# A change to a kernel

A Trainium2 kernel in Tile for eight cores. Each change is traced through the code before it is run; then its result is given, and at the end why.

## The inputs

From the reference program:

~~~python
D_MODEL = 1024
BATCH = 1
SEQ = 1024
DEPTH = 2
GRID_W = 64
CTX_LEN = 256
N_MIXERS = 4
ATT_HEADS = 8
ATT_DK = 64
ATT_DV = 2 * ATT_DK
ATT_QK_WIDTH = ATT_HEADS * 2 * ATT_DK
ATT_WIDTH = ATT_HEADS * ATT_DV
Q_BLOCK = 128
ROPE_BASE = 10000.0
CONF_WIDTH = D_MODEL
CONF_KW = 31
SC_WIDTH = D_MODEL
SC_KW = 3
POOL_WIDTH = D_MODEL
POOL_WINDOWS = (2, 4, 8, 16)
POOL_GROUP = POOL_WIDTH // len(POOL_WINDOWS)
DEEPNORM_ALPHA = (2 * DEPTH) ** 0.25
DEEPNORM_BETA = (8 * DEPTH) ** -0.25
LN_EPS = 1e-5
kernel_name = "hybrid_interleaved_diffusion_block"
_drawn_inputs = setup_float32
def setup_float32(seed: int = 0) -> dict:
    key = jax.random.key(0)
    ks = iter(jax.random.split(key, 64))
    nrm = lambda shape, s: jax.random.normal(next(ks), shape, jnp.float32) * s
    nA, nB, nC, nD = (_layers_of_kind(k) for k in range(N_MIXERS))
    D = D_MODEL
    return {
        "x": nrm((BATCH, SEQ, D), 1.0),
        "c": nrm((BATCH, D), 1.0),
        "ctx": nrm((BATCH, CTX_LEN, D), 1.0),
        "c_ctx": nrm((D,), 1.0),
        "mod_w": nrm((DEPTH, D, 3 * D), D ** -0.5),
        "mod_b": nrm((DEPTH, 3 * D), 0.02),
        "ln_g": 1.0 + nrm((DEPTH, D), 0.05),
        "ln_b": nrm((DEPTH, D), 0.02),
        "attn_w_in": nrm((nA, D, 2 * ATT_QK_WIDTH + 2 * ATT_WIDTH), D ** -0.5),
        "attn_w_out": nrm((nA, ATT_WIDTH, D), ATT_WIDTH ** -0.5 * DEEPNORM_BETA),
        "attn_lambda_q1": nrm((nA, ATT_DK), 0.1),
        "attn_lambda_k1": nrm((nA, ATT_DK), 0.1),
        "attn_lambda_q2": nrm((nA, ATT_DK), 0.1),
        "attn_lambda_k2": nrm((nA, ATT_DK), 0.1),
        "attn_subln_g": 1.0 + nrm((nA, ATT_DV), 0.05),
        "conf_w_in": nrm((nB, D, 3 * CONF_WIDTH), D ** -0.5),
        "conf_dw_w": nrm((nB, CONF_KW, CONF_WIDTH), CONF_KW ** -0.5),
        "conf_dw_b": nrm((nB, CONF_WIDTH), 0.02),
        "conf_ln_g": 1.0 + nrm((nB, CONF_WIDTH), 0.05),
        "conf_ln_b": nrm((nB, CONF_WIDTH), 0.02),
        "conf_w_out": nrm((nB, CONF_WIDTH, D), CONF_WIDTH ** -0.5 * DEEPNORM_BETA),
        "sc_w_in": nrm((nC, D, 4 * SC_WIDTH), D ** -0.5),
        "sc_conv_w": nrm((nC, SC_KW, SC_WIDTH), SC_KW ** -0.5),
        "sc_w_out": nrm((nC, SC_WIDTH, D), SC_WIDTH ** -0.5 * DEEPNORM_BETA),
        "pool_w_in": nrm((nD, D, 2 * POOL_WIDTH), D ** -0.5),
        "pool_w_group": nrm((nD, len(POOL_WINDOWS), POOL_GROUP, POOL_GROUP), POOL_GROUP ** -0.5),
        "pool_scale": 1.0 + nrm((nD, POOL_WIDTH), 0.1),
        "pool_w_out": nrm((nD, POOL_WIDTH, D), POOL_WIDTH ** -0.5 * DEEPNORM_BETA),
    }
def setup_float32(seed=0):
    import zlib
    import numpy as np
    out = dict(_drawn_inputs(seed))
    spreads = {}
    factors = {'mod_b': 5.643,
     'attn_lambda_q1': 200.0,
     'attn_lambda_q2': 45.952,
     'attn_lambda_k2': 23.464,
     'attn_subln_g': 8.0,
     'conf_dw_b': 8.0,
     'conf_ln_g': 8.0,
     'conf_ln_b': 29.984}
    for name, (base, spread) in spreads.items():
        noise = np.random.default_rng([zlib.crc32(name.encode()), seed]).standard_normal(out[name].shape)
        drawn = base * np.exp(spread * noise) if base else spread * noise
        out[name] = __import__('jax').numpy.asarray(drawn.astype(out[name].dtype))
    for name, factor in factors.items():
        out[name] = (out[name] * factor).astype(out[name].dtype)
    return out
def setup_inputs():
    return {k: jnp.asarray(v).astype(jnp.bfloat16) for k, v in setup_float32(0).items()}
~~~

## The kernel

This version passes the check below. Parts that the changes do not touch are left out, as marked.

~~~python
import math
import numpy as np
import ml_dtypes
import concourse.bass as bass
from concourse import mybir
from concourse.masks import make_identity
from concourse.libnrt import logical_to_physical_core_id, get_dma_mask_from_physical
BF = mybir.dt.bfloat16
F32 = mybir.dt.float32
AF = mybir.ActivationFunctionType
OP = mybir.AluOpType
AX = mybir.AxisListType
G = [list(range(8))]
W8 = ("core_a", "core_b", "hbm")
ALPHA = math.sqrt(2.0)
EPS = 1e-5
LR_LO, LR_HI = math.exp(-60.0), math.exp(60.0)
NSUM = 2048
def input_shard_spec():
    return {
        "x": (None, W8, None),
        "ctx": (None, W8, None),
        "c": (None, W8),
        "c_ctx": (W8,),
        "mod_w": (None, W8, None),
        "conf_dw_w": (None, None, W8),
        "conf_dw_b": (None, W8),
    }
def _consts():
# ... lines 30 to 34 left out
    ang = np.concatenate([ar, ar, ac, ac], -1).astype(np.float32)
    cos = np.concatenate([np.cos(ang).T] * 2, 0)
    sin = np.concatenate([np.sin(ang).T] * 2, 0)
    rm = np.zeros((128, 128), np.float32)
# ... lines 39 to 50 left out
    cb = np.concatenate([rm, e4, msk, sel], 1).astype(bf)
    return cb, cos.astype(bf), sin.astype(bf)
def kernel(tc, ins, outs):
    nc = tc.nc
# ... lines 55 to 60 left out
    with tc.sbuf_pool(name="sb", bufs=1) as sb, tc.sbuf_pool(name="wk", bufs=2) as wk, \
            tc.psum_pool(name="ps", bufs=1) as pp, \
            tc.manual_schedule(engines={mybir.EngineType.PE, mybir.EngineType.DVE, mybir.EngineType.Activation}):
        def S(shape, dt, name, tag=None):
            return sb.tile(shape, dt, name=name, tag=tag or name)
        def big():
            return pp.tile([128, 1024], F32, name="big", tag="big", bufs=2)
        def av(name):
            return pp.tile([128, 512], F32, name=name, tag="av", bufs=3)
        pre = [True]
        def misc(shape, dt):
            if pre[0]:
                return pp.tile(shape, dt, name="avm", tag="av", bufs=3)
            return pp.tile(shape, dt, name="misc", tag="misc", bufs=1)
# ... lines 75 to 87 left out
        ld(out=co[:], in_=ins["ctx"][0])
        ld(out=mbr[:], in_=ins["mod_b"].rearrange("l (i p) -> (l i) p", p=128))
        wact = S([1, 1], F32, "wact")
        nc.scalar.activation(wact[:], warm[0:1, 0:1], AF.Tanh)
        ident_t = S([128, 128], BF, "ident")
        make_identity(nc, ident_t[:])
        ident = ident_t[:]
        onesb_t = S([128, 128], BF, "onesb")
        onesf_t = S([128, 128], F32, "onesf")
        nc.gpsimd.memset(onesb_t[:], 1.0)
        nc.gpsimd.memset(onesf_t[:], 1.0)
        onesb, onesf = onesb_t[:], onesf_t[:]
        def fill(n):
            fp_ = pp.tile([128, 512], F32, name="fill", tag="misc", bufs=1)
            for _ in range(n):
                nc.tensor.matmul(fp_[:], lhsT=warm[:, 0:128], rhs=warm[:], start=True, stop=True)
        fill(5)
        def fill_big(n):
            fp_ = big()
            for _ in range(n):
                nc.tensor.matmul(fp_[:, 0:512], lhsT=warm[:, 0:128], rhs=warm[:], start=True, stop=True)
        wi = ins["attn_w_in"][0].rearrange("(k p) n -> p k n", p=128)
        wvz = S([128, 8, 256], BF, "wvz")
        wa = [S([128, 8, 128], BF, f"wa{j}") for j in range(2)]
        ld(out=wa[0][:], in_=wi[:, :, bass.ds(pid * 128, 128)])
        rm = cb[:, 0:128]
        e4 = cb[:, 128:160]
        msk = cb[0:32, 160:164]
        sel = cb[0:32, 164:172]
        mm = nc.tensor.matmul
        negh = S([128, 1], F32, "negh")
        nc.gpsimd.memset(negh[:], -0.5)
        inv = S([128, 1], BF, "inv")
        nc.gpsimd.memset(inv[:], 1.0 / 1024)
        def tr(o, i, idn):
            mm(o, lhsT=i, rhs=idn, start=True, stop=True, is_transpose=True)
        xT = S([128, 8, 128], BF, "xT")
        cxT = S([128, 8, 32], BF, "cxT")
        def xtr(j):
            tps = pp.tile([128, 2, 128], BF, name="tps", tag="av", bufs=3)
            for i in range(2):
                k = 2 * j + i
                tr(tps[:, i, :], xo[:, 128 * k:128 * k + 128], ident)
            nc.vector.tensor_copy(xT[:, 2 * j:2 * j + 2, :], tps[:])
        xtr(0)
        cth = S([128, 2], F32, "cth")
        nc.scalar.activation(cth[:], ccol[:], AF.Tanh, scale=0.5)
        chf = S([128, 2], F32, "chf")
        csl = S([128, 2], BF, "csl")
        nc.vector.tensor_scalar_mul(chf[:], ccol[:], 0.5)
        nc.vector.scalar_tensor_tensor(csl[:], cth[:], 1.0, chf[:], op0=OP.add, op1=OP.mult)
        xal = S([128, 4, 8, 2, 128], BF, "xal", "xal")
        xall = [xal[:, j] for j in range(4)]
        cal = S([128, 8, 8, 32], BF, "cal")
        def modpart(n, mw, mps, w):
            for i in range(n):
                last = mm(mps[:, i * w:i * w + w], lhsT=mw[:, 128 * i:128 * i + 128], rhs=csl[:, 0:w], start=(i == 0), stop=True,
                          skip_group_check=True)
            return last
        xtr(1)
        xtr(2)
        xtr(3)
        fill(1)
        mps0 = misc([128, 32], F32)
        colev = modpart(16, mw0, mps0, 2)
        col0 = S([128, 32], F32, "mcol0")
        nc.vector.tensor_copy(col0[:], mps0[:])
        cps_ = pp.tile([128, 8, 32], BF, name="ctps", tag="av", bufs=3)
        for k in range(8):
            tr(cps_[:, k, :], co[:, 128 * k:128 * k + 128], ident[0:32, 0:32])
        nc.vector.tensor_copy(cxT[:], cps_[:])
        mbp = misc([128, 48], BF)
        tr(mbp[:], mbr[:], ident[0:48, 0:48])
        mbc = S([128, 48], F32, "mbc")
        nc.vector.tensor_copy(mbc[:], mbp[:])
        for l in range(2):
            nc.vector.tensor_scalar_add(mbc[:, 24 * l + 8:24 * l + 16], mbc[:, 24 * l + 8:24 * l + 16], 1.0)
        fill(4)
        mcp0 = S([128, 8, 32], F32, "mcp0")
        with tc.collective(replica_groups=G, shared_outs=[xal[:], cal[:], mcp0[:]], sems=6) as cc:
            def agx(j):
                return cc.remote_dma_broadcast_einops(xall[j], xT[:, 2 * j:2 * j + 2, :], remote_sem=cc.sems[j],
                                                      repeat="R p k f -> S p R k f")
            n0 = agx(0)
            nr = cc.remote_dma_broadcast_einops(mcp0[:], col0[:], remote_sem=cc.sems[4], repeat="R p f -> S p R f")
            n1, n2, n3 = agx(1), agx(2), agx(3)
            n4 = cc.remote_dma_broadcast_einops(cal[:], cxT[:], remote_sem=cc.sems[5], repeat="R p k f -> S p R k f")
            cc.wait_inc(cc.sems[0], n0, acquire=[xall[0]])
            fence0 = cc.wait_inc(cc.sems[4], nr, acquire=[mcp0[:]])
            cc.wait_inc(cc.sems[1], n1, acquire=[xall[1]])
            cc.wait_inc(cc.sems[2], n2, acquire=[xall[2]])
            cc.wait_inc(cc.sems[3], n3, acquire=[xall[3]])
            fence1 = cc.wait_inc(cc.sems[5], n4, acquire=[cal[:]])
        def after(inst, fence):
            tc.add_manual_dep(inst.ins, fence.ins.name, mybir.DependencyInfo(mybir.DependencyClass.Sync, mybir.DependencyReason.DATA))
        def ldl(fence, **kw):
            after(nc.sync.dma_start(**kw), fence)
        ldl(colev, out=wa[1][:], in_=wi[:, :, bass.ds(pid * 128 + 1024, 128)])
        cos = S([128, 1024], BF, "cos")
        sin = S([128, 1024], BF, "sin")
        mwg = S([128, 1024], BF, "mwg", "mw")
        lq = S([64, 4], BF, "lq")
        sg = S([128, 1], BF, "sg")
        ldl(fence0, out=cb[:], in_=d_cb[:])
        ldl(fence0, out=cos[:], in_=d_cos[:])
        ldl(fence0, out=sin[:], in_=d_sin[:])
        ldl(fence0, out=wvz[:, :, 0:128], in_=wi[:, :, bass.ds(pid * 128 + 2048, 128)])
        ldl(fence0, out=mwg[:], in_=ins["mod_w"][0, :, 2048:3072])
        ldl(fence0, out=wvz[:, :, 128:256], in_=wi[:, :, bass.ds(pid * 128 + 3072, 128)])
        for j, n in enumerate(["attn_lambda_q1", "attn_lambda_k1", "attn_lambda_q2", "attn_lambda_k2"]):
            ldl(fence0, out=lq[:, j:j + 1], in_=ins[n].rearrange("o p -> p o"))
        ldl(fence0, out=sg[:], in_=ins["attn_subln_g"].rearrange("o p -> p o"))
        W = {}
        wc = []
        rowb = []
        def modsum(dst, src, bias):
            nc.vector.tensor_reduce(dst, src, axis=AX.X, op=OP.add)
            nc.vector.tensor_add(dst, dst, bias)
        def misc1(shape, dt):
            return pp.tile(shape, dt, name="misc", tag="misc", bufs=1)
        def gate_diag(l, g):
            gc = S([128, 8], F32, f"gatec{l}")
            nc.vector.tensor_scalar_mul(gc[:], g, 1.0 / ALPHA)
            gd = S([128, 8, 128], BF, f"gated{l}", "gated")
            for k in range(8):
                nc.vector.tensor_scalar_mul(gd[:, k, :], ident, gc[:, k:k + 1])
            W["gd", l] = gd
            W["gr", l] = S([128, 1024], BF, f"gater{l}", "gater")
        def gate_mm(l, h):
            ps = misc1([128, 512], F32)
            mm(ps[:], lhsT=onesb, rhs=W["gd", l][:, 4 * h:4 * h + 4, :].rearrange("p a b -> p (a b)"), start=True, stop=True)
            W["gps", l, h] = ps
        def gate_ev(l, h):
            nc.vector.tensor_copy(W["gr", l][:, 512 * h:512 * h + 512], W["gps", l, h][:])
        mc0 = S([128, 16, 2], F32, "mc0")
        modsum(mc0[:], mcp0[:].rearrange("p r (i w) -> p i w r", w=2), mbc[:, 0:16].unsqueeze(2).to_broadcast([128, 16, 2]))
        hx = [S([128, 1024], BF, f"hx{k}") for k in range(8)]
        hc = [S([128, 256], BF, f"hc{k}") for k in range(8)]
        qT = S([128, 1024], BF, "qT")
        kT = S([128, 1280], BF, "kT")
        qk0 = [big(), big()]
        qk1 = [av("qps1"), av("kps1")]
        def mod_x(k):
            xa = xall[k // 2]
            nc.vector.tensor_scalar(hx[k][:].rearrange("p (r f) -> p r f", r=8), xa[:, :, k % 2, 0:128],
                                    mc0[:, 8 + k, 0:1], mc0[:, k, 0:1], op0=OP.mult, op1=OP.add)
        def mod_c(k):
            nc.scalar.activation(hc[k][:].rearrange("p (r f) -> p r f", r=8), cal[:, :, k, :], AF.Identity,
                                 scale=mc0[:, 8 + k, 1:2], bias=mc0[:, k, 1:2])
        def proj(dst, w, h, kk):
            for k in kk:
                mm(dst[:, 0:512], lhsT=wa[w][:, k, :], rhs=hx[k][:, 512 * h:512 * h + 512], start=(k == 0), stop=(k == 7))
        qb = {}
        def evac(which, h):
            t = wk.tile([128, 512], BF, name="qb", bufs=4)
            src = (qk0, qk1)[h][which]
            nc.scalar.copy(t[:], src[:, 0:512])
            t1 = wk.tile([128, 512], BF, name="t1", bufs=4)
            (nc.vector if h == 0 else nc.gpsimd).tensor_tensor(out=t1[:], in0=t[:], in1=cos[:, 512 * h:512 * h + 512], op=OP.mult)
            qb[which, h] = t, t1
        def rope_mm(which, h, ps):
            mm(ps, lhsT=rm, rhs=qb[which, h][0][:], start=True, stop=True)
            qb[which, h] += (ps, wk.tile([128, 512], BF, name="t2"))
        def rope_sin(which, h):
            _, t1, ps, t2 = qb[which, h]
            nc.vector.tensor_mul(t2[:], ps, sin[:, 512 * h:512 * h + 512])
        def rope_add(which, h):
            _, t1, ps, t2 = qb[which, h]
            nc.vector.tensor_add((qT, kT)[which][:, 512 * h:512 * h + 512], t1[:], t2[:])
        for j in range(3):
            for k in (2 * j, 2 * j + 1):
                mod_x(k)
            for k in (2 * j, 2 * j + 1):
                proj(qk0[0], 0, 0, (k,))
                proj(qk1[0], 0, 1, (k,))
            for k in (2 * j, 2 * j + 1):
                proj(qk0[1], 1, 0, (k,))
                proj(qk1[1], 1, 1, (k,))
        for k in (6, 7):
            mod_x(k)
        for k in range(8):
            mod_c(k)
        kk = (6, 7)
        proj(qk0[0], 0, 0, kk)
        proj(qk0[1], 1, 0, kk)
        evac(0, 0)
        evac(1, 0)
        proj(qk1[1], 1, 1, kk)
        rope_mm(0, 0, qk0[0][:, 512:1024])
        proj(qk1[0], 0, 1, kk)
        evac(1, 1)
        evac(0, 1)
        rope_mm(1, 0, qk0[1][:, 512:1024])
        rope_sin(0, 0)
        rope_sin(1, 0)
        rope_add(0, 0)
        rope_add(1, 0)
        vts = [S([128, 129], BF, f"vt{t}") for t in range(10)]
        for t in range(10):
            nc.gpsimd.memset(vts[t][:, 128:129], 1.0)
        gz = S([128, 8, 128], F32, "gz")
        def pv(t, ps=None):
            ps = ps or misc1([128, 128], F32)[:]
            for k in range(8):
                mm(ps, lhsT=hx[k][:, 128 * t:128 * t + 128], rhs=wvz[:, k, 0:128], start=(k == 0), stop=(k == 7))
            nc.vector.tensor_copy(vts[t][:, 0:128], ps)
        def pz_mm(t, ps):
            for i in range(2):
                for k in range(8):
                    mm(ps[:, i, :], lhsT=hx[k][:, 128 * (t + i):128 * (t + i) + 128], rhs=wvz[:, k, 128:256],
                       start=(k == 0), stop=(k == 7))
        def pz_th(ps):
            th = wk.tile([128, 2, 128], F32, name="thz", bufs=2)
            nc.scalar.activation(th[:], ps, AF.Tanh, scale=0.5)
            return th
        def pz_gz(t, ps, th):
            nc.vector.scalar_tensor_tensor(gz[:, t:t + 2, :], th[:], 1.0, ps, op0=OP.add, op1=OP.mult)
        def pz(t):
            ps = misc1([128, 2, 128], F32)
            pz_mm(t, ps)
            pz_gz(t, ps[:], pz_th(ps[:]))
        def vctx():
            ps = misc1([128, 256], F32)
            for i in range(2):
                for k in range(8):
                    mm(ps[:, 128 * i:128 * i + 128], lhsT=hc[k][:, 128 * i:128 * i + 128], rhs=wvz[:, k, 0:128],
                       start=(k == 0), stop=(k == 7))
            for i in range(2):
                nc.vector.tensor_copy(vts[8 + i][:, 0:128], ps[:, 128 * i:128 * i + 128])
        def rsqrt_(dst, var, eps):
            n = dst.shape[1]
            ve = wk.tile([128, 4], F32, name="ve")
            nc.vector.tensor_scalar_add(ve[:, 0:n], var, eps)
            nc.gpsimd.tensor_tensor(out=dst, in0=ve[:, 0:n], in1=negh[:].to_broadcast([128, n]), op=OP.pow)
        def fold_sg():
            sgc = S([128, 1], F32, "sgc")
            nc.vector.tensor_scalar_mul(sgc[:], sg[:], 0.4)
            nc.vector.tensor_scalar_mul(W["gr", 0][:], W["gr", 0][:], sgc[:])
        def prep_lambda():
            lpf = S([64, 2], F32, "lpf")
            nc.vector.tensor_mul(lpf[:, 0:1], lq[:, 0:1], lq[:, 1:2])
            nc.vector.tensor_mul(lpf[:, 1:2], lq[:, 2:3], lq[:, 3:4])
            lps = misc1([128, 2], F32)
            mm(lps[:], lhsT=onesf[0:64, :], rhs=lpf[:], start=True, stop=True)
            le = S([128, 2], F32, "le")
            lsb = S([128, 2], F32, "lsb")
            nc.vector.tensor_copy(lsb[:], lps[:])
            nc.scalar.activation(le[:], lsb[:], AF.Exp)
            nlam = S([128, 1], F32, "nlam")
            nc.vector.scalar_tensor_tensor(nlam[:], le[:, 1:2], -0.2, le[:, 0:1], op0=OP.add, op1=OP.subtract)
            W["nlam"] = nlam
        def prep_vec():
            vps = misc1([128, 33], BF)
            tr(vps[:], vrow[:], ident[0:33, 0:33])
            vcol = S([128, 33], F32, "vcol")
            nc.vector.tensor_copy(vcol[:], vps[:])
            W["vcol"] = vcol
        def prep_mod1():
            mc1 = S([128, 24], F32, "mc1")
            modsum(mc1[:], mcp1[:].rearrange("p r i -> p i r"), mbc[:, 24:48])
            vcol = W["vcol"]
            acol = S([128, 8], F32, "acol")
            bcol = S([128, 8], F32, "bcol")
            nc.vector.tensor_mul(acol[:], vcol[:, 16:24], mc1[:, 8:16])
            nc.vector.tensor_mul(bcol[:], vcol[:, 24:32], mc1[:, 8:16])
            nc.vector.tensor_add(bcol[:], bcol[:], mc1[:, 0:8])
            W["acol"], W["bcol"] = acol, bcol
            gate_diag(1, mc1[:, 16:24])
        def prep_conv():
            wrep = S([32, 4, 4, 32], BF, "wrep")
            nc.vector.tensor_tensor(out=wrep[:], in0=wcr[:].rearrange("p (g c) -> p g c", g=4).unsqueeze(2).to_broadcast([32, 4, 4, 32]),
                                    in1=msk.unsqueeze(1).unsqueeze(3).to_broadcast([32, 4, 4, 32]), op=OP.mult)
            W["wrep"] = wrep
        def prep_conv2():
            wrep = W["wrep"]
            wps = misc1([128, 32], F32)
            for g in range(4):
                mm(wps[:, 8 * g:8 * g + 8], lhsT=wrep[:, g].rearrange("p s c -> p (s c)"), rhs=sel, start=True, stop=True)
            wcol = S([128, 32], BF, "wcol")
            nc.vector.tensor_copy(wcol[:], wps[:])
            w4 = S([128, 32, 32], BF, "w4")
            nc.gpsimd.tensor_tensor(out=w4[:], in0=wcol[:].unsqueeze(2).to_broadcast([128, 32, 32]),
                                    in1=e4.unsqueeze(1).to_broadcast([128, 32, 32]), op=OP.mult)
            W["w4"] = w4
        def gfold(l, key, ks):
            def f():
                w = wo if l == 0 else W["wco"]
                for k in ks:
                    nc.vector.tensor_mul(w[:, k, :], w[:, k, :], W["gr", l][:])
            return f
        kcps = misc1([128, 256], F32)
        for k in range(8):
            mm(kcps[:], lhsT=wa[1][:, k, :], rhs=hc[k][:], start=(k == 0), stop=(k == 7))
        nc.scalar.copy(kT[:, 1024:1280], kcps[:])
        gmp = misc1([128, 8], F32)
# ... lines 383 to 411 left out
        def gate0_sum():
            g0 = S([128, 8], F32, "g0")
            modsum(g0[:], gcp[:].rearrange("p r i -> p i r"), mbc[:, 16:24])
            gate_diag(0, g0[:])
        rope_mm(1, 1, av("rk1")[:])
        rope_mm(0, 1, av("rq1")[:])
        rope_sin(1, 1)
        rope_sin(0, 1)
        pv(0)
        pre[0] = False
# ... lines 422 to 427 left out
        def score(s):
            qh, kt = s // 10, s % 10
            sp = big()
            ks = slice(128 * kt, 128 * kt + 128)
            for m in range(2):
                hp = slice(64 * m, 64 * m + 64)
                mm(sp[:, 512 * m:512 * m + 512], lhsT=kT[hp, ks], rhs=qT[hp, 512 * qh:512 * qh + 512], start=True, stop=True)
            p = wk.tile([128, 1024], BF, name="pexp", bufs=4)
            nc.scalar.activation(p[:], sp[:], AF.Exp, scale=0.125)
            pts[s] = p
        def slot(b, i):
            q, m = i // 2, i % 2
            bank, c = (m, q) if q < 3 else (2, m)
            return b[bank][:, 129 * c:129 * c + 129]
        def attend(s):
            qh, kt = s // 10, s % 10
            if kt == 0:
                accs[qh] = [av(f"acc{b}") for b in range(3)]
            p = pts[s]
            for i in range(8):
                c0 = 512 * (i % 2) + 128 * (i // 2)
                mm(slot(accs[qh], i), lhsT=p[:, c0:c0 + 128], rhs=vts[kt][:], start=(kt == 0 and i in (0, 1, 6)),
                   stop=(kt == 9), skip_group_check=True)
        def NB(b):
            return 3 if b < 2 else 2
        def view(acc, b):
            return acc[b][:, 0:129 * NB(b)].rearrange("p (a c) -> p a c", c=129)
        def rows(qh):
            lr = lrs[:, 8 * qh:8 * qh + 8]
            lr2 = lr.rearrange("p (m q) -> p m q", m=2)
            for b, dst in enumerate((lr[:, 0:3], lr[:, 4:7], lr2[:, :, 3])):
                nc.vector.reciprocal(dst, view(accs[qh], b)[:, :, 128])
            lm = S([128, 4], F32, f"lm{qh}")
            nc.vector.tensor_scalar_mul(lm[:], lr[:, 4:8], W["nlam"][:])
            return lr, lm
        def diag_dg(qh):
            W["dg"] = wk.tile([128, 4, 128], BF, name="dg", bufs=1)
            for i in range(4):
                nc.vector.tensor_scalar_mul(W["dg"][:, i, :], ident, rs[:, 4 * qh + i:4 * qh + i + 1])
        def diag_t(qh, ptiles, copies):
            for i in range(4):
                t = ptiles[i // 2]
                mm(t[:, 128 * (i % 2):128 * (i % 2) + 128], lhsT=og[:, 4 * qh + i, :], rhs=W["dg"][:, i, :], start=True, stop=True)
            for j in range(2):
                copies[j](yT[:, 4 * qh + 2 * j:4 * qh + 2 * j + 2, :].rearrange("p a b -> p (a b)"), ptiles[j])
        def load_silu():
            t = wk.tile([1, 1], F32, name="wact2")
            nc.scalar.activation(t[:], warm[0:1, 0:1], AF.Silu)
        def combine(qh):
            lr, lm = rows(qh)
            if qh == 1:
                W["pz", 4] = misc1([128, 2, 128], F32)
                W["pz", 6] = zt[0][:, 512:768].rearrange("p (a b) -> p a b", a=2)
                pz_mm(4, W["pz", 4])
                inr = S([128, 16], F32, "inr")
                nc.vector.tensor_scalar(inr[:], lrs[:], LR_HI, None, op0=OP.is_lt)
                cnt = S([128, 1], F32, "cnt")
                nc.vector.scalar_tensor_tensor(inr[:], lrs[:], LR_LO, inr[:], op0=OP.is_gt, op1=OP.mult, accum_out=cnt[:])
                W["gps"] = zt[0][0:1, 0:1]
                mm(W["gps"], lhsT=cnt[:], rhs=onesf[:, 0:1], start=True, stop=True)
                pz_mm(6, W["pz", 6])
            W["o", qh] = S([128, 4, 128], F32, f"o{qh}")
            for i in range(4):
                t0 = wk.tile([128, 128], F32, name="t0", bufs=4)
                nc.scalar.activation(t0[:], slot(accs[qh], 2 * i)[:, 0:128], AF.Copy, scale=lr[:, i:i + 1])
                nc.vector.scalar_tensor_tensor(W["o", qh][:, i, :], slot(accs[qh], 2 * i + 1)[:, 0:128], lm[:, i:i + 1], t0[:],
                                               op0=OP.mult, op1=OP.add)
        def sumsq(qh, i, act=False):
            if i == 0:
                W["ss", qh] = S([128, 4], F32, f"ss{qh}")
            o = W["o", qh][:, i, :]
            jk = wk.tile([128, 128], F32, name="jk")
            if act:
                nc.scalar.activation(jk[:], o, AF.Square, scale=1.0 / math.sqrt(512.0), accum_out=W["ss", qh][:, i:i + 1])
            else:
                nc.vector.scalar_tensor_tensor(jk[:], o, 1.0 / (512 if qh else 128), o, op0=OP.mult, op1=OP.mult,
                                               accum_out=W["ss", qh][:, i:i + 1])
        def gated(qh, i, e):
            e.tensor_tensor(out=og[:, 4 * qh + i, :], in0=W["o", qh][:, i, :], in1=gz[:, 4 * qh + i, :], op=OP.mult)
        def post0b():
            for i in range(4):
                sumsq(0, i)
            rsqrt_(rs[:, 0:4], W["ss", 0][:], EPS)
            for i in range(4):
                gated(0, i, nc.gpsimd)
        def post0c():
            pt = misc1([128, 512], F32)
            diag_t(0, (pt[:, 0:256], pt[:, 256:512]), (nc.vector.tensor_copy, nc.vector.tensor_copy))
        def safe_attention():
            qz = S([128, 2, 128], BF, "qz", "jk0")
            nc.vector.memset(qz[:], 0.0)
            with tc.For_i(0, 8) as qt:
                for m in range(2):
                    hp = slice(64 * m, 64 * m + 64)
                    nc.vector.tensor_copy(qz[hp, m, :], qT[hp, bass.ds(qt * 128, 128)])
                ls = wk.tile([128, 4], F32, name="ls")
                mx = wk.tile([128, 4], F32, name="mxs")
                acc = av("sacc")
                for m in range(2):
                    sa, sc = big(), big()
                    q = qz[:, m, :]
                    mm(sa[:, 0:512], lhsT=q, rhs=kT[:, 0:512], start=True, stop=True)
                    mm(sa[:, 512:1024], lhsT=q, rhs=kT[:, 512:1024], start=True, stop=True)
                    mm(sc[:, 0:256], lhsT=q, rhs=kT[:, 1024:1280], start=True, stop=True)
                    nc.vector.tensor_reduce(mx[:, 0:1], sa[:], axis=AX.X, op=OP.max)
                    nc.vector.tensor_reduce(mx[:, 1:2], sc[:, 0:256], axis=AX.X, op=OP.max)
                    nc.vector.tensor_tensor(out=mx[:, 2:3], in0=mx[:, 0:1], in1=mx[:, 1:2], op=OP.max)
                    nc.vector.tensor_scalar_mul(mx[:, 3:4], mx[:, 2:3], -0.125)
                    pa = wk.tile([128, 1024], BF, name="pa", tag="pexp", bufs=4)
                    pb = wk.tile([128, 1024], BF, name="pb", tag="pexp", bufs=4)
                    nc.scalar.activation(pa[:], sa[:], AF.Exp, scale=0.125, bias=mx[:, 3:4])
                    nc.scalar.activation(pb[:, 0:256], sc[:, 0:256], AF.Exp, scale=0.125, bias=mx[:, 3:4])
                    for k2 in range(5):
                        tpp = misc([128, 2, 128], BF)
                        for i in range(2):
                            kt = 2 * k2 + i
                            tr(tpp[:, i, :], pa[:, 128 * kt:128 * kt + 128] if kt < 8 else pb[:, 128 * (kt - 8):128 * (kt - 8) + 128], ident)
                        pT = wk.tile([128, 2, 128], BF, name="pT", tag="t1", bufs=4)
                        nc.vector.tensor_copy(pT[:], tpp[:])
                        for i in range(2):
                            mm(acc[:, 256 * m:256 * m + 129], lhsT=pT[:, i, :], rhs=vts[2 * k2 + i][:],
                               start=(k2 == 0 and i == 0), stop=(k2 == 4 and i == 1))
                    nc.vector.reciprocal(ls[:, m:m + 1], acc[:, 256 * m + 128:256 * m + 129])
                nc.vector.tensor_mul(ls[:, 2:3], ls[:, 1:2], W["nlam"][:])
                t0 = wk.tile([128, 128], F32, name="st0", tag="t0", bufs=4)
                nc.vector.tensor_scalar_mul(t0[:], acc[:, 0:128], ls[:, 0:1])
                oo = wk.tile([128, 128], F32, name="so", tag="t0", bufs=4)
                nc.vector.scalar_tensor_tensor(oo[:], acc[:, 256:384], ls[:, 2:3], t0[:], op0=OP.mult, op1=OP.add)
                jk = wk.tile([128, 128], F32, name="sjk", tag="jk")
                nc.vector.scalar_tensor_tensor(jk[:], oo[:], 1.0 / 128, oo[:], op0=OP.mult, op1=OP.mult, accum_out=ls[:, 3:4])
                rr = wk.tile([128, 4], F32, name="srs")
                rsqrt_(rr[:, 0:1], ls[:, 3:4], EPS)
                nc.vector.scalar_tensor_tensor(og[:, bass.ds(qt, 1), :].rearrange("p a b -> p (a b)"), oo[:], rr[:, 0:1],
                                               gz[:, bass.ds(qt, 1), :].rearrange("p a b -> p (a b)"), op0=OP.mult, op1=OP.mult)
            nc.vector.memset(rs[:], 2.0)
            tp = misc([128, 4, 128], BF)
            for i in range(4):
                tr(tp[:, i, :], og[:, i, :], ident)
            nc.vector.tensor_copy(yT[:, 0:4, :], tp[:])
        hooks = {s: [lambda s=s: pv(s + 3)] for s in range(5)}
        hooks[0] += [lambda: rope_add(1, 1), lambda: rope_add(0, 1)]
        hooks[3] += [gate0_sum]
        hooks[8] = [fold_sg]
        hooks[5] = [vctx]
        hooks[4] = [lambda: gate_ev(0, 0)] + hooks[4]
        hooks[7] = [lambda: gate_ev(0, 1), prep_conv]
        hooks[9] = [gfold(0, 0, (0,))]
        hooks[10] = [gfold(0, 0, (1,)), gfold(0, 0, (2,))]
        hooks[11] = [gfold(0, 0, (3,))]
        hooks[12] = [post0b, gfold(0, 0, (4,))]
        hooks[13] = [gfold(0, 0, (5,))]
        hooks[14] = [gfold(0, 0, (6,))]
        hooks[15] = [lambda: diag_dg(0), gfold(0, 0, (7,))]
        hooks[17] = [post0c]
        before = {6: lambda: pz(0), 8: lambda: pz(2)}
        after_ = {3: lambda: gate_mm(0, 0), 4: prep_lambda, 6: lambda: gate_mm(0, 1), 9: lambda: combine(0), 11: prep_conv2, 13: prep_vec, 16: load_silu}
        score(0)
        score(1)
        pv(1, av("pv1")[:, 0:128])
        pv(2)
        for s in range(20):
            if s in before:
                before[s]()
            if s < 18 and s % 2 == 0:
                score(s + 2)
                score(s + 3)
            for f in hooks.get(s, ()):
                f()
            attend(s)
            if s in after_:
                after_[s]()
        zt = [big(), big()]
        combine(1)
        sumsq(1, 0, True)
        sumsq(1, 1, True)
        nc.scalar.activation(gz[:, 4:6, :], W["pz", 4][:], AF.Silu)
        flag = S([1, 1], mybir.dt.int32, "flag")
        nc.scalar.copy(flag[:], W["gps"])
        sumsq(1, 2)
        sumsq(1, 3)
        nc.scalar.activation(gz[:, 6:8, :], W["pz", 6], AF.Silu)
        rsqrt_(rs[:, 4:8], W["ss", 1][:], EPS / 4)
        for i in range(4):
            gated(1, i, nc.vector)
        modpart(24, mw1, zt[1][:, 0:24], 1)
        col1 = S([128, 24], F32, "mcol1")
        nc.scalar.copy(col1[:], zt[1][:, 0:24])
        mcp1 = S([128, 8, 24], F32, "mcp1")
        fv = nc.values_load(flag[0:1, 0:1], min_val=0, max_val=NSUM)
        with tc.If(fv < NSUM):
            safe_attention()
        pt1 = [big(), big()]
        diag_dg(1)
        diag_t(1, [t[:, 0:256] for t in pt1], (nc.vector.tensor_copy, nc.vector.tensor_copy))
        load_silu()
        yA = S([128, 8, 128], BF, "yA", "xT")
        with tc.collective(replica_groups=G, shared_outs=[yA[:], mcp1[:]], sems=2) as cc:
            n1 = cc.remote_dma_broadcast_einops(mcp1[:], col1[:], remote_sem=cc.sems[1], repeat="R p f -> S p R f")
            n = cc.remote_dma_broadcast_einops(yA[:], yT[:], remote_sem=cc.sems[0], rearrange="R p S f -> S p R f")
            cc.wait_inc(cc.sems[1], n1, acquire=[mcp1[:]])
            fence3 = cc.wait_inc(cc.sems[0], n, acquire=[yA[:]])
        u4 = S([128, 4, 1056], BF, "u4", "mw")
        vcol, w4 = W["vcol"], W["w4"]
        g0r, b0r = rowb
        wco = S([128, 8, 1024], BF, "wco", "xal")
        ldl(fence3, out=wco[:], in_=ins["conf_w_out"][0].rearrange("(k p) n -> p k n", p=128))
        W["wco"] = wco
        g1r = S([128, 1024], BF, "ln_g1", "cos")
        b1r = S([128, 1024], BF, "ln_b1", "sin")
        ldl(fence3, out=g1r[:], in_=ins["ln_g"][1].partition_broadcast(128))
        ldl(fence3, out=b1r[:], in_=ins["ln_b"][1].partition_broadcast(128))
        GR = ((0, 512), (512, 384), (896, 128))
        xps = [av(f"xp{g}") for g in range(3)]
        for ps, (c0, n) in zip(xps, GR):
            mm(ps[:, 0:n], lhsT=ident, rhs=xo[:, c0:c0 + n], start=True, stop=False)
        fill(4)
        prep_mod1()
        acol, bcol = W["acol"], W["bcol"]
        nc.vector.memset(u4[:, :, 0:16], 0.0)
        nc.vector.memset(u4[:, :, 1036:1056], 0.0)
        st0 = S([128, 3, 6], F32, "st0")
        for g, (ps, (c0, n)) in enumerate(zip(xps, GR)):
            for k in range(8):
                mm(ps[:, 0:n], lhsT=yA[:, k, :], rhs=wo[:, k, c0:c0 + n], start=False, stop=(k == 7))
            nc.vector.bn_stats(st0[:, g, :], ps[:, 0:n])
        tps2 = [big(), big()]
        W["gps1"] = tps2[1][:, 0:512], tps2[1][:, 512:1024]
        for h in range(2):
            mm(W["gps1"][h], lhsT=onesb, rhs=W["gd", 1][:, 4 * h:4 * h + 4, :].rearrange("p a b -> p (a b)"),
               start=True, stop=True)
        fill(4)
        mv0 = S([128, 2], F32, "mv0")
        nc.vector.bn_aggr(mv0[:], st0[:])
# ... lines 661 to 664 left out
        xc = [S([128, 512], BF, f"xc{h}", f"wa{h}") for h in range(2)]
        nc.scalar.activation(xc[0][:], xps[0][:], AF.Identity, bias=nmu0[:])
        nc.vector.tensor_scalar(xc[1][:, 0:384], xps[1][:, 0:384], mv0[:, 0:1], None, op0=OP.subtract)
        nc.scalar.activation(xc[1][:, 384:512], xps[2][:, 0:128], AF.Identity, bias=nmu0[:])
        dg0 = S([128, 128], BF, "dg0")
        nc.vector.tensor_scalar_mul(dg0[:], ident, rst0[:])
# ... lines 671 to 677 left out
        for k in range(8):
            if (k // 2) % 2:
                nc.scalar.activation(h1[k][:], tb[k], AF.Identity, scale=acol[:, k:k + 1], bias=bcol[:, k:k + 1])
            else:
                nc.vector.tensor_scalar(h1[k][:], tb[k], acol[:, k:k + 1], bcol[:, k:k + 1], op0=OP.mult, op1=OP.add)
        for h in range(2):
            nc.vector.tensor_copy(W["gr", 1][:, 512 * h:512 * h + 512], W["gps1"][h])
        gfold(1, 1, range(4))()
        x1 = S([128, 1024], BF, "x1", "hx1")
        for h in range(2):
            nc.scalar.activation(x1[:, 512 * h:512 * h + 512], xc[h][:], AF.Copy, scale=rst0[:])
        nc.gpsimd.tensor_tensor(out=x1[:], in0=x1[:], in1=g0r[:], op=OP.mult)
        nc.gpsimd.tensor_tensor(out=x1[:], in0=x1[:], in1=b0r[:], op=OP.add)
        uT = S([128, 8, 128], BF, "uT", "hx2")
        for j in range(2):
# ... lines 693 to 700 left out
            th = wk.tile([128, 512], F32, name="thg", tag="th")
            nc.scalar.activation(th[:], gg[:], AF.Tanh, scale=0.5)
            for e in range(2):
                nc.vector.scalar_tensor_tensor(uT[:, 4 * j + 2 * e:4 * j + 2 * e + 2, :].rearrange("p a b -> p (a b)"),
                                               th[:, 256 * e:256 * e + 256], 1.0, gas[e][:, 0:256], op0=OP.add, op1=OP.mult)
            if j == 0:
                gfold(1, 1, range(4, 8))()
        with tc.collective(replica_groups=G, shared_outs=[u4[:]], sems=1) as cc:
            n = 0
# ... lines 710 to 725 left out
        def stats(hs):
            for k in range(hs.start, hs.stop):
                for a, src in enumerate((cv, sq)):
                    mm(stp[:, k, a:a + 1], lhsT=src[:, k, :], rhs=inv[:], start=(k == 0 and a == 0), stop=True,
                       skip_group_check=True)
        prev = None
        for t0_, n in ((0, 512), (512, 384), (896, 128)):
# ... lines 733 to 739 left out
            hs = slice(t0_ // 128, (t0_ + n) // 128)
            nc.scalar.activation(cv[:, hs, :].rearrange("p a b -> p (a b)"), cps[:, 0:n], AF.Identity, bias=vcol[:, 32:33])
            nc.vector.tensor_mul(sq[:, hs, :], cv[:, hs, :], cv[:, hs, :])
            prev = hs
# ... lines 744 to 756 left out
        me = S([128, 2], F32, "me")
        nc.vector.tensor_reduce(me[:], sta[:].rearrange("p r a -> p a r"), axis=AX.X, op=OP.add)
        meb = S([128, 1], BF, "meb")
        nc.scalar.copy(meb[:], me[:, 0:1])
        nm2 = S([128, 1], F32, "nm2")
        nc.vector.scalar_tensor_tensor(nm2[:], me[:, 0:1], -1.0, me[:, 0:1], op0=OP.mult, op1=OP.mult)
        va = S([128, 1], F32, "va")
        nc.vector.scalar_tensor_tensor(va[:], me[:, 1:2], EPS, nm2[:], op0=OP.add, op1=OP.add)
        rst = S([128, 1], BF, "rst")
        nc.gpsimd.tensor_tensor(out=rst[:], in0=va[:], in1=negh[:], op=OP.pow)
        bps = [misc1([128, 128], F32), big()]
        bst = [S([128, 128], BF, f"bst{a}") for a in range(2)]
# ... lines 769 to 774 left out
        for ps, (c0, n) in zip(fps, GR):
# ... lines 776 to 778 left out
        def sub_(a, b):
            nc.vector.tensor_sub(n1[:, a:b, :], ct[:, a:b, :], bc[0].to_broadcast([128, b - a, 128]))
        def mul_(a, b):
            nc.vector.tensor_mul(n1[:, a:b, :], n1[:, a:b, :], bc[1].to_broadcast([128, b - a, 128]))
            for k in range(a, b):
                nc.scalar.activation(thv[:, k, :], n1[:, k, :], AF.Silu, scale=vcol[:, k:k + 1], bias=vcol[:, 8 + k:9 + k])
        def gate_(a, b):
            nc.vector.tensor_mul(y2[:, a:b, :], thv[:, a:b, :], zs[:, a:b, :])
# ... lines 787 to 789 left out
        nc.scalar.copy(bst[1][:], bps[1][:, 0:128])
        fill(4)
        mul_(0, 1)
        mul_(1, 2)
# ... lines 794 to 801 left out
        gate_(6, 8)
        for kk in ((0,), (1,), (2, 3), (4, 5, 6, 7)):
            for ps, (c0, n) in zip(fps, GR):
                for k in kk:
                    mm(ps[:, 0:n], lhsT=y2[:, k, :], rhs=wco[:, k, c0:c0 + n], start=False, stop=(k == 7))
        st1 = S([128, 3, 6], F32, "st1")
        for g, (ps, (c0, n)) in enumerate(zip(fps, GR)):
# ... lines 809 to 817 left out
        xh = S([128, 512], BF, "xh", "hx3")
        nc.vector.scalar_tensor_tensor(tf[:], fps[0][:], mv1[:, 0:1], g1r[:, 0:512], op0=OP.subtract, op1=OP.mult)
        nc.scalar.activation(xh[:, 0:384], fps[1][:, 0:384], AF.Identity, bias=nmu1[:])
        nc.scalar.activation(xh[:, 384:512], fps[2][:, 0:128], AF.Identity, bias=nmu1[:])
        for q in range(2):
            cs = slice(256 * q, 256 * q + 256)
            nc.scalar.activation(xh[:, cs], xh[:, cs], AF.Copy, scale=rst1[:])
            nc.vector.scalar_tensor_tensor(xf[:, cs], tf[:, cs], rst1[:], b1r[:, cs], op0=OP.mult, op1=OP.add)
        for q in range(2):
            cs = slice(256 * q, 256 * q + 256)
# ... lines 828 to 830 left out
        NP = 4
        CW = 1024 // NP
        with tc.collective(replica_groups=G, shared_outs=[wo[:]], sems=NP) as cc:
            for arm in tc.SwitchCoreId([mybir.EngineType.Pool], n=128):
# ... lines 835 to 838 left out
                if me_ == 0:
# ... lines 840 to 842 left out
                    for i in range(NP):
                        cc.wait_inc(cc.sems[i], tot, acquire=[wo[:, :, CW * i:CW * i + CW]])
                else:
                    for i in range(NP):
                        cs = slice(CW * i, CW * i + CW)
# ... lines 848 to 855 left out
~~~

## The check

Each version is built for the chip and then run in the instruction-level simulator with its race detector on. The run must end, and the outputs must be finite and agree with the reference within bounds. A version can fail by a data race, a semaphore race, a deadlock, NaN or inf, wrong values, a read of memory that it has not written, or a refusal by the build. The simulator fills memory that was never written with NaN and refuses most reads of bytes that still belong to an earlier tile. Tile gives a tile its slot at its first write; tiles of one tag take their slots in the order in which the code first writes them, while other ready work may be reordered; a deadlock over slots is found when the kernel is built.

## Change 1, to the kernel above

~~~diff
--- before.py
+++ after.py
@@ -162,7 +162,7 @@
         nc.vector.tensor_copy(mbc[:], mbp[:])
         for l in range(2):
             nc.vector.tensor_scalar_add(mbc[:, 24 * l + 8:24 * l + 16], mbc[:, 24 * l + 8:24 * l + 16], 1.0)
-        fill(4)
+        fill(7)
         mcp0 = S([128, 8, 32], F32, "mcp0")
         with tc.collective(replica_groups=G, shared_outs=[xal[:], cal[:], mcp0[:]], sems=6) as cc:
             def agx(j):
@@ -232,8 +232,8 @@
             nc.vector.tensor_scalar(hx[k][:].rearrange("p (r f) -> p r f", r=8), xa[:, :, k % 2, 0:128],
                                     mc0[:, 8 + k, 0:1], mc0[:, k, 0:1], op0=OP.mult, op1=OP.add)
         def mod_c(k):
-            nc.scalar.activation(hc[k][:].rearrange("p (r f) -> p r f", r=8), cal[:, :, k, :], AF.Identity,
-                                 scale=mc0[:, 8 + k, 1:2], bias=mc0[:, k, 1:2])
+            nc.vector.tensor_scalar(hc[k][:].rearrange("p (r f) -> p r f", r=8), cal[:, :, k, :],
+                                    mc0[:, 8 + k, 1:2], mc0[:, k, 1:2], op0=OP.mult, op1=OP.add)
         def proj(dst, w, h, kk):
             for k in kk:
                 mm(dst[:, 0:512], lhsT=wa[w][:, k, :], rhs=hx[k][:, 512 * h:512 * h + 512], start=(k == 0), stop=(k == 7))
@@ -243,7 +243,7 @@
             src = (qk0, qk1)[h][which]
             nc.scalar.copy(t[:], src[:, 0:512])
             t1 = wk.tile([128, 512], BF, name="t1", bufs=4)
-            (nc.vector if h == 0 else nc.gpsimd).tensor_tensor(out=t1[:], in0=t[:], in1=cos[:, 512 * h:512 * h + 512], op=OP.mult)
+            nc.vector.tensor_tensor(out=t1[:], in0=t[:], in1=cos[:, 512 * h:512 * h + 512], op=OP.mult)
             qb[which, h] = t, t1
         def rope_mm(which, h, ps):
             mm(ps, lhsT=rm, rhs=qb[which, h][0][:], start=True, stop=True)
@@ -254,31 +254,22 @@
         def rope_add(which, h):
             _, t1, ps, t2 = qb[which, h]
             nc.vector.tensor_add((qT, kT)[which][:, 512 * h:512 * h + 512], t1[:], t2[:])
-        for j in range(3):
-            for k in (2 * j, 2 * j + 1):
-                mod_x(k)
-            for k in (2 * j, 2 * j + 1):
-                proj(qk0[0], 0, 0, (k,))
-                proj(qk1[0], 0, 1, (k,))
-            for k in (2 * j, 2 * j + 1):
-                proj(qk0[1], 1, 0, (k,))
-                proj(qk1[1], 1, 1, (k,))
-        for k in (6, 7):
+        for k in range(8):
             mod_x(k)
+            proj(qk0[0], 0, 0, (k,))
+            proj(qk1[0], 0, 1, (k,))
+        evac(0, 0)
+        evac(0, 1)
+        proj(qk0[1], 1, 0, range(4))
+        rope_mm(0, 0, qk0[0][:, 512:1024])
+        rope_sin(0, 0)
+        proj(qk0[1], 1, 0, range(4, 8))
         for k in range(8):
             mod_c(k)
-        kk = (6, 7)
-        proj(qk0[0], 0, 0, kk)
-        proj(qk0[1], 1, 0, kk)
-        evac(0, 0)
         evac(1, 0)
-        proj(qk1[1], 1, 1, kk)
-        rope_mm(0, 0, qk0[0][:, 512:1024])
-        proj(qk1[0], 0, 1, kk)
+        proj(qk1[1], 1, 1, range(8))
         evac(1, 1)
-        evac(0, 1)
         rope_mm(1, 0, qk0[1][:, 512:1024])
-        rope_sin(0, 0)
         rope_sin(1, 0)
         rope_add(0, 0)
         rope_add(1, 0)
@@ -569,7 +560,7 @@
         hooks[3] += [gate0_sum]
         hooks[8] = [fold_sg]
         hooks[5] = [vctx]
-        hooks[4] = [lambda: gate_ev(0, 0)] + hooks[4]
+        hooks[6] = [lambda: gate_ev(0, 0)]
         hooks[7] = [lambda: gate_ev(0, 1), prep_conv]
         hooks[9] = [gfold(0, 0, (0,))]
         hooks[10] = [gfold(0, 0, (1,)), gfold(0, 0, (2,))]
@@ -580,7 +571,7 @@
         hooks[15] = [lambda: diag_dg(0), gfold(0, 0, (7,))]
         hooks[17] = [post0c]
         before = {6: lambda: pz(0), 8: lambda: pz(2)}
-        after_ = {3: lambda: gate_mm(0, 0), 4: prep_lambda, 6: lambda: gate_mm(0, 1), 9: lambda: combine(0), 11: prep_conv2, 13: prep_vec, 16: load_silu}
+        after_ = {4: prep_lambda, 5: lambda: gate_mm(0, 0), 6: lambda: gate_mm(0, 1), 9: lambda: combine(0), 11: prep_conv2, 13: prep_vec, 16: load_silu}
         score(0)
         score(1)
         pv(1, av("pv1")[:, 0:128])
~~~

### Trace

1. The hunks, in order:
   - `fill(4)` becomes `fill(7)`: three more matmuls into one `misc` tile.
   - `mod_c` moves from ScalarE to VectorE; it reads `cal` and `mc0` and writes `hc[k]`.
   - The `evac` multiply for h=1 moves from GpSimd to VectorE; it writes `t1`.
   - The projection block is reordered: q for both halves, then k; banks `qk0`, `qk1`; tags `big`, `av`, `qb`, `t1`, `t2`.
   - `gate_ev(0, 0)` moves from the head of `hooks[4]` to a new `hooks[6]`.
   - `gate_mm(0, 0)` moves from `after_[3]` to `after_[5]`; tag `misc`, one buffer.

2. `fill(7)`: each matmul writes `fp_[:]`, [128, 512] fp32, one 2 KiB bank, with start and stop. They are all on TensorE, and nothing reads the tile. `warm` is read already by the earlier fills. Only time is added.

3. `mod_c` on VectorE: the input is `cal[:, :, k, :]`, shape [128, 8, 32]; the output view of `hc[k]` is [128, 8, 32]. The scalars `mc0[:, 8 + k, 1:2]` and `mc0[:, k, 1:2]` are [128, 1] and share fp32, which the Trainium skill's page on VectorE scalar operands requires. All operands start at partition 0. `mod_x` has the same form with column 0. Does `cal` arrive first? `fence1 = cc.wait_inc(cc.sems[5], n4, acquire=[cal[:]])` acquires it, and that wait depends on no projection. Closed.

4. `evac` on VectorE for h=1: `t` is bf16 SBUF, `cos` is bf16 SBUF, `t1` is bf16, all on 128 partitions. `t1` has 4 buffers and four evacs write it, in the order (0,0), (0,1), (1,0), (1,1). `qb` also has 4. No slot has to be reused here.

5. The projections. In the loop k=0..7, `mod_x(k)` writes `hx[k]`, then `proj(qk0[0], 0, 0, (k,))` and `proj(qk1[0], 0, 1, (k,))` read it. Start is at k=0 and stop at k=7 in each. The k projection is split into `range(4)` and `range(4, 8)`: start at 0, stop at 7, with `rope_mm(0, 0, qk0[0][:, 512:1024])` between them. Can that matmul clear the open group? `qk0[0]` and `qk0[1]` are separate `big` tiles, and columns 512:1024 form the second 2 KiB bank of `qk0[0]`. The zero region is a whole bank, so the k group in `qk0[1]` columns 0:512 is untouched. `evac(0, 0)` reads the first bank of `qk0[0]` after its group closed. Closed.

6. Slots around it: `av` first writes run `qps1`, `kps1`, `rk1`, `rq1`. Three buffers hold the first three; `rq1` needs `qps1` free, whose reader is the ScalarE copy of `evac(0, 1)`, issued long before. `t2` has two: `rope_sin(0, 0)` and `rope_sin(1, 0)` fill them, and `rope_add(0, 0)` and `rope_add(1, 0)` read them before `rope_sin(1, 1)` writes again. `qb[0, 0]` holds `ps` and `t2` when `rope_sin(0, 0)` runs, since `rope_mm(0, 0, ...)` appended them earlier in the code. DVE reaches `rope_sin(0, 0)` before the eight `mod_c`; its matmul needs only `qb` from `evac(0, 0)` and `rm`. No circle.

7. The gate pair. The loop body runs `before[s]`, then the scores, then `hooks[s]`, then `attend(s)`, then `after_[s]`. `gate_mm` takes `ps = misc1([128, 512], F32)`, which is tag `misc` with `bufs=1`, and keeps it in `W["gps", l, h]`. `gate_ev` is its only reader: `nc.vector.tensor_copy(W["gr", l][...], W["gps", l, h][:])`.
   - Before the change: `gate_mm(0, 0)` at the end of s=3, and `gate_ev(0, 0)` first in `hooks[4]`, ahead of `pv(7)`, the next user of `misc`. At s=4 only scores precede it, on `big`.
   - After the change at s=4: `pv(7)` writes and copies out its tile, then `prep_lambda` does so. At s=5: `vctx` writes and copies out, `attend(5)`, then `gate_mm(0, 0)` writes the single slot.
   - `gate0_sum` in `hooks[3]` has already made `W["gd", 0]`, so the operands exist.

8. s=6. Question: does anything take `misc` between `gate_mm(0, 0)` and `gate_ev(0, 0)`? `before = {6: lambda: pz(0), ...}` runs first. `pz(0)` does `ps = misc1([128, 2, 128], F32)`, then `pz_mm`, `pz_th`, `pz_gz`. Only after that, and after `score(8)` and `score(9)`, comes `hooks[6] = [lambda: gate_ev(0, 0)]`. So a second `misc` tile is wanted while the first still has an unissued reader.

9. Can the scheduler move `gate_ev` ahead? `tc.manual_schedule(engines={PE, DVE, Activation})` names the engines of every instruction involved, so each keeps the order of the code.
   - TensorE: `gate_mm(0, 0)`, then `pz_mm(0)`, whose first write needs the slot.
   - The slot is released after `gate_ev(0, 0)`, the last accessor of the gate tile.
   - VectorE: `pz_gz(0)` stands before `gate_ev(0, 0)`.
   - `pz_gz(0)` reads `ps` and `th`; `th` comes from the ScalarE Tanh of `ps`; both need `pz_mm(0)`.

   The circle is `pz_mm(0)` → slot → `gate_ev(0, 0)` → `pz_gz(0)` → `pz_mm(0)`. Even without a fixed DVE order, the reader sits later in the code than the first write that needs its slot.

10. The other gate half: `gate_mm(0, 1)` in `after_[6]` and `gate_ev(0, 1)` first in `hooks[7]`; `before` has no 7, and scores are issued only at even s. That pair is sound. `fold_sg` at s=8 comes after both evictions. The omitted lines (383 to 411, 422 to 427) lie before the s loop and cannot reorder `before[6]` and `hooks[6]`.

11. Weighing: steps 2 to 6 leave nothing open. Step 9 is certain on every schedule: a one-buffer PSUM tag whose held tile is read only after the next tile of the tag has to be written and consumed on the same in-order VectorE queue. The forecast is a slot deadlock at `pz(0)` in s=6, found when the kernel is built, before any value is computed.

Verdict before the run: it deadlocks (chance of passing: 3 in 100).

### Result

The version deadlocked.

~~~text
concourse.bass_interp.DeadlockException: Deadlock detected!
Tile misc_664 (needed by I-665, InstMatmult from kernel.py::288) is waiting for a slot of tag 'misc' (without tag= or offset=, a tile's tag is its name) of pool 'ps' (bufs=1); all of that tag's slots are held by misc_662.
If the tiles on a line above must be live at the same time, raise bufs= for their tag or give some of them another tag.
Core 0, ins I-666, InstMatmult from kernel.py::288 deadlocked waiting for instruction I-665, InstMatmult from kernel.py::288 to start in instruction I-666
Core 0, ins I-667, InstMatmult from kernel.py::288 deadlocked waiting for instruction I-666, InstMatmult from kernel.py::288 to start in instruction I-667
Core 0, ins I-674, InstMatmult from kernel.py::288 deadlocked waiting for instruction I-672, InstMatmult from kernels/tile_own_f
~~~

## Trying a fix

Steps 8 and 9 found this: `misc_664`, wanted by I-665 at kernel.py::288, is the tile of `pz(0)`, and `misc_662` is the one `gate_mm(0, 0)` fills. Its reader must stand before `pz(0)`, still in s=6. I-666 and I-667 follow I-665; the message is cut after I-674.

~~~diff
--- before.py
+++ after.py
@@ -561,5 +561,4 @@
         hooks[8] = [fold_sg]
         hooks[5] = [vctx]
-        hooks[6] = [lambda: gate_ev(0, 0)]
         hooks[7] = [lambda: gate_ev(0, 1), prep_conv]
         hooks[9] = [gfold(0, 0, (0,))]
@@ -571,5 +570,5 @@
         hooks[15] = [lambda: diag_dg(0), gfold(0, 0, (7,))]
         hooks[17] = [post0c]
-        before = {6: lambda: pz(0), 8: lambda: pz(2)}
+        before = {6: lambda: (gate_ev(0, 0), pz(0)), 8: lambda: pz(2)}
         after_ = {4: prep_lambda, 5: lambda: gate_mm(0, 0), 6: lambda: gate_mm(0, 1), 9: lambda: combine(0), 11: prep_conv2, 13: prep_vec, 16: load_silu}
         score(0)
~~~

The copy of the gate tile now needs only `gate_mm(0, 0)`, and it frees the one `misc` slot before `pz_mm(0)` asks for it. `pz(0)` frees the slot in turn for `gate_mm(0, 1)`, whose copy opens `hooks[7]`. `fold_sg` at s=8 still follows both copies. No tile or buffer is added. The remaining risk is a fault in the reordered projections or in left-out lines that the deadlock hid, which weighs little. Chance of passing: 88 in 100.

The patched version passed the check.

The run confirms that copying out the gate tile ahead of `pz(0)` removes the deadlock, and the whole set of kept hunks passes; no hunk was tested alone, and the patched version was not run on a chip. The patch cures the fault and gives up only the place in `hooks[6]`. "Its reader must stand before `pz(0)`" is too strong: `gate_mm(0, 0)` could instead be moved behind `pz(0)`, ahead of the copy.

## Why change 1 failed

A tile of a one-buffer tag has to be read out before the next tile of that tag is first written. The limit comes from `bufs=1` in `misc1`, and the fixed engine order from `tc.manual_schedule`. Before the change `gate_ev(0, 0)` stood first in `hooks[4]`, ahead of `pv(7)`, and only scores on `big` came between it and `gate_mm(0, 0)`.

On a chip. The build stops while the instructions are being ordered, so no program exists and nothing reaches a chip.

The trace in hindsight. The forecast was right; steps 8 and 9 decided it, with the full circle through `pz_gz(0)`.

Step 10 rightly calls the other pair sound: with `gate_mm(0, 1)` in `after_[6]` and `gate_ev(0, 1)` first in `hooks[7]`, no `misc` tile comes between them, and the patched version keeps that pair as it was. The last sentence of step 9 is true of the code's order but would not prove a deadlock alone, since without the fixed VectorE order `gate_ev(0, 0)` could be moved ahead as ready work; the manual schedule carries the proof.

The slot counts of steps 4 and 6 agree with the printed code: four `t1` and `qb` evacs for four buffers, and `qps1` free before `rq1`. The deadlock shows nothing against steps 2 to 6. The patched version keeps their hunks and passes, which bears them out together and not one by one.

To carry over. When a hook that writes a tile of a one-buffer tag, or the hook that reads it, is moved in a schedule run in code order, list every user of that tag between the two, in the loop body's real order of `before`, hooks and `after_`.
